# A change to a kernel

A Trainium2 kernel in raw Bass. Each change is traced through the code before it is run; then its result is given, and at the end why.

## The inputs

From the reference program:

~~~python
D_MODEL = 1024
BATCH = 1
SEQ = 1024
DEPTH = 2
DEC_BATCH = 8
DEC_SEQ = 8
PAST_LEN = 512
PAGE_SIZE = 128
N_MIXERS = 2
N_GDN = (DEPTH + 1) // 2
N_NSA = DEPTH // 2
GDN_HEADS = 8
GDN_DK = 128
GDN_DV = 128
GDN_CONV = 4
GDN_CHUNK = 64
GDN_QKV = GDN_HEADS * (2 * GDN_DK + GDN_DV)
GDN_IN = GDN_QKV + GDN_HEADS * GDN_DV + 2 * GDN_HEADS
NSA_HEADS = 16
NSA_KV_GROUPS = 2
NSA_HPG = NSA_HEADS // NSA_KV_GROUPS
NSA_DH = 64
NSA_KV_DIM = NSA_KV_GROUPS * NSA_DH
CMP_LEN = 32
CMP_STRIDE = 16
CMP_HID = 256
SEL_BLOCK = 64
SEL_TOP = 16
WINDOW = 512
Q_BLOCK = 128
NSA_IN = NSA_HEADS * NSA_DH + 6 * NSA_KV_DIM + 3 * NSA_HEADS
D_FF = ((-(-8 * D_MODEL // 3) + 255) // 256) * 256
RMS_EPS = 1e-6
L2_EPS = 1e-6
NEG_BIG = -1e30
kernel_name = 'hybrid_gdn_nsa_decoder_step'
~~~

The reference program's inputs, by name, type and shape:

~~~text
x_prompt: float32 [1, 1024, 1024]
x_sample: float32 [8, 8, 1024]
cache_nsa_kv: float32 [1, 40, 128, 4, 2, 64]
cache_nsa_win: float32 [1, 8, 512, 2, 2, 64]
state_gdn: float32 [1, 8, 8, 128, 128]
state_gdn_conv: float32 [1, 8, 3, 3072]
page_table: int32 [8, 4]
norm1_w: float32 [2, 1024]
norm2_w: float32 [2, 1024]
final_norm_w: float32 [1024]
gdn_w_in: float32 [1, 1024, 4112]
gdn_conv_w: float32 [1, 4, 3072]
gdn_A_log: float32 [1, 8]
gdn_dt_bias: float32 [1, 8]
gdn_norm_w: float32 [1, 128]
gdn_w_out: float32 [1, 1024, 1024]
nsa_w_in: float32 [1, 1024, 1840]
nsa_pe_k: float32 [1, 32, 64]
nsa_pe_v: float32 [1, 32, 64]
nsa_cmp_w1_k: float32 [1, 2048, 256]
nsa_cmp_w2_k: float32 [1, 256, 64]
nsa_cmp_w1_v: float32 [1, 2048, 256]
nsa_cmp_w2_v: float32 [1, 256, 64]
nsa_w_out: float32 [1, 1024, 1024]
ffn_w_in: float32 [2, 1024, 5632]
ffn_w_out: float32 [2, 2816, 1024]
~~~

## The kernel

This version passes the check below. Parts that the changes do not touch are left out, as marked.

~~~python
from contextlib import ExitStack
import numpy as np
import concourse.bass as bass
from concourse import mybir
F32 = mybir.dt.float32
I32 = mybir.dt.int32
ALU = mybir.AluOpType
ACT = mybir.ActivationFunctionType
AX = mybir.AxisListType
ds = bass.ds
P = 128
D = 1024
KD = D // P
TP = 1024
NB, TS = 8, 8
NS = NB * TS
NT = TP + NS
# ... lines 18 to 20 left out
PAST = 512
# ... lines 22 to 34 left out
def const_table():
    cols = []
    def add(name, a):
        a = np.asarray(a, np.float32)
        full = np.zeros((P, a.shape[1]), np.float32)
        full[:a.shape[0]] = a
        CONST[name] = (sum(c.shape[1] for c in cols), a.shape[1])
        cols.append(full)
    i = np.arange(P)[:, None]
    j = np.arange(P)[None, :]
    add("ident", i == j)
    add("ones", np.ones((P, P)))
    add("eps", np.full((P, 1), EPS))
    add("eps_dk", np.full((P, 1), EPS * P))
    add("one", np.ones((P, 1)))
    add("upper", i <= j)
    add("strict", i > j)
    i8, j8 = i[:NS], j[:, :NS]
    same = (i8 // TS) == (j8 // TS)
    add("upper_s", same & (i8 <= j8))
# ... lines 55 to 60 stand in the diff
            add(f"mt{s}", m.T)
    i32 = np.arange(P)[:, None] % 32
    j32 = np.arange(32)[None, :]
    def lower_block(s):
        return (j32 // (2 * s) == i32 // (2 * s)) & (j32 // s % 2 == 1) & (i32 // s % 2 == 0)
# ... lines 66 to 69 left out
    add("causal_add", np.where(j <= i, 0, NEG))
    add("far_add", np.where(j >= i, 0, NEG))
    n = np.arange(64)[None, :]
    for qt in range(TP // P):
        add(f"cmp_add{qt}", np.where(16 * n + 31 <= qt * P + i, 0, NEG)[:, :NCMP])
    add("row_has_cmp", i >= 31)
    t = i % TS
    k8 = np.arange(TS)[None, :]
# ... lines 78 to 85 left out
def open_core(nc, ctx, io):
# ... lines 87 to 91 left out
    def sb(name, cols):
        return ctx.enter_context(nc.sbuf_tensor(name, [P, cols], F32))
# ... lines 94 to 107 left out
    c.ps = ctx.enter_context(nc.psum_tensor("ps", [P, 4096], F32))
# ... lines 109 to 112 left out
def const(c, name):
    o, w = CONST[name]
    return c.ct[:, o:o + w]
def take(c, cols):
    a = c.work[:, c.at:c.at + cols]
    c.at += cols
    assert c.at <= c.W, c.at
    return a
# ... lines 121 to 133 left out
def sems(nc, ctx, c, *names):
    c.n += 1
    new = [nc.alloc_semaphore(f"{n}_{c.n}") for n in names]
    c.open_sems += new
    return new
# ... lines 139 to 152 left out
SUB = HT // 2
# ... lines 154 to 164 left out
        mm = pe.matmul(bank(c, b + n)[:, 0:SUB], const(c, "ones"), p.sq[:, o:o + SUB], start=False, stop=True)
# ... lines 166 to 190 left out
class OutWeights:
    def __init__(self, c, hk, bufs, tokens, pu):
# ... lines 193 to 196 left out
        self.gl, self.ul, self.uh, self.gh = [sems(c.nc, None, c, *[f"{name}_loaded{n}" for n in range(2)]) for name in
# ... lines 198 to 219 left out
def out_stage(c, ow, src, npc, rhs, loaded, p, after=None, back=(), first_back=None, late_back=None, arrived=(), carried=None, kept=()):
    nc = c.nc
    hk = ow.hk
    STEPS, PAIRS = 8, 4
# ... lines 224 to 240 left out
    with ExitStack() as ctx:
        pd, cp, u2, x11, x22a, x22b, x12, x21, t1, t2, t3, t4, s1, s2, s3, s4, pa, sqd, added, summed, root, inv = sems(
# ... lines 243 to 245 left out
        with nc.Block() as block:
            @block.sync
            def _(sp):
# ... lines 249 to 259 left out
                def load_in_turn(n):
                    sp.wait_ge(pd, done(n - 1, 1))
                    sp.wait_ge(s2, n)
# ... lines 263 to 271 left out
                def load_set(n):
                    if n >= 2:
                        if n - 2 >= F:
                            sp.wait_ge(pd, done(n - 2, 1))
                        sp.wait_ge(s2, n - 1)
# ... lines 277 to 591 left out
    f.wb, f.s1, f.s2, f.s4, slots = [], [], [], [], []
# ... lines 593 to 598 left out
    f.p1, f.u2, f.u3 = [[take(c, SUB) for _ in range(2)] for _ in range(3)]
# ... lines 600 to 639 left out
def quad_weights(f):
    W, E = f.W, f.E
# ... lines 642 to 651 left out
def ffn_stages(c, layer, pre, before, which, after):
# ... lines 653 to 687 left out
    p1, u2, u3 = temps[0:2], temps[2:4], temps[4:6]
# ... lines 689 to 693 left out
    with ExitStack() as ctx:
# ... lines 695 to 707 left out
        with nc.Block() as block:
# ... lines 709 to 766 left out
            def _(pe):
# ... lines 768 to 770 left out
                def product(a, n, w, t, first):
                    for k in range(HK):
                        ins = pe.matmul(acc(a, n), w[:, k, :], t[:, k, a * SUB:(a + 1) * SUB], start=(first and k == 0), stop=(k == HK - 1),
                                        skip_group_check=True)
# ... lines 775 to 869 left out
            def _(dve):
# ... lines 871 to 903 left out
                def one_level(a, n):
                    if n == 1:
                        dve.wait_ge(mm1, 7 * a + 2)
                        dve.wait_ge(av1, 3 * a + 1)
                        dve.tensor_tensor(u2[a], p1[a], acc(a, 1), ALU.add).then_inc(dv1, 1)
                    elif n == 2:
                        dve.wait_ge(mm1, 7 * a + 3)
                        dve.wait_ge(dv1, 5 * a + 1)
                        dve.tensor_tensor(u3[a], u2[a], acc(a, 2), ALU.add).then_inc(dv1, 1)
# ... lines 913 to 916 left out
                    elif n == 4:
                        dve.wait_ge(mm1, 7 * a + 6)
                        dve.tensor_tensor(hid_at(1, 0, a), u2[a], acc(a, 2), ALU.add).then_inc(dv1, 1)
                    else:
                        dve.wait_ge(mm1, 7 * a + 7)
                        dve.tensor_tensor(hid_at(1, 1, a), u2[a], acc(a, 3), ALU.add).then_inc(dv1, 1)
# ... lines 923 to 962 left out
                def add(into, a, b):
                    dve.tensor_tensor(X(into), X(a), X(b), ALU.add).then_inc(oa, 1)
# ... lines 965 to 1004 left out
            def _(pool):
                def mix():
# ... lines 1007 to 1009 left out
                    pool.tensor_tensor(f.s1[1], u[:, lo, :], u[:, hi, :], ALU.add).then_inc(wmix, 1)
                    pool.wait_ge(wmix, 1)
                    pool.tensor_tensor(f.s2[1], f.s1[1], g[:, lo, :], ALU.subtract).then_inc(wmix, 1)
                    pool.tensor_tensor(u[:, lo, :], g[:, lo, :], u[:, lo, :], ALU.subtract).then_inc(wmix, 1)
                    pool.wait_ge(wmix, 2)
                    pool.tensor_tensor(f.s4[1], g[:, hi, :], f.s2[1], ALU.subtract).then_inc(wmix, 1)
                def part(a):
                    pool.wait_ge(dv1, 5 * a + 4)
                    pool.wait_ge(av1, 3 * a + 2)
                    pool.tensor_tensor(hid_at(1, 0, a), hid_at(1, 0, a), p1[a], ALU.mult).then_inc(pv1, 1)
# ... lines 1020 to 1044 left out
                            ins = pool.tensor_tensor(w["s1"][:, x], w["ul"][:, x], w["uh"][:, x], ALU.add)
                        elif n == 2:
                            ins = pool.tensor_tensor(w["s2"][:, x], w["s1"][:, x], w["gl"][:, x], ALU.subtract)
# ... lines 1048 to 1138 left out
NPAR = 6 * 9
# ... lines 1140 to 1144 left out
C = 32
STEPS = [("p1", 0), ("p1", 1), ("p2", 0), ("p2", 1)]
for _l in range(NL):
    STEPS.append(("P", _l))
    if _l in S_AT:
        STEPS.append(("sP", S_AT.index(_l)))
    STEPS.append(("Y", _l))
# ... lines 1152 to 1158 stand in the diff
E_SQ = [E_V[2] + 2 * UNIT + m + 1 for m in range(3)]
E_SK = [E_SQ[2] + m + 1 for m in range(3)]
E_Z = [E_V[2] + UNIT, E_V[2] + 2 * UNIT, E_SK[2] + UNIT]
# ... lines 1162 to 1169 stand in the diff
    done = 0
    for n, s in enumerate(STEPS[:-1]):
        done += fill_count(s)
        if done >= count:
            return n
    return len(STEPS) - 1
def fill_through(*step):
    return sum(fill_count(s) for s in STEPS[:STEPS.index(step) + 1])
TAPS = [[fill_through("P", l) for l in (1, 2, 3, 4)],
        [fill_through("Y", 5)] * 2 + [fill_through("u", 0), fill_through("u", 1)],
        [E_V[2], E_V[2] + 2, fill_through("u", 4), fill_through("u", 5)]]
class Turn:
    def __init__(self, parts, more):
        self.left = sorted(parts, key=lambda e: e[0]) if more else []
    def before(self, *step):
        while self.left and step_of(self.left[0][0]) <= STEPS.index(step):
            self.left.pop(0)[1]()
class Group:
    def __init__(self, n, r, o, c0, up, banks):
        self.n, self.r, self.o, self.c0, self.up = n, r, o, c0, up
        self.X, self.Y, self.Z = [512 * b for b in banks]
def gdn_stage(c):
# ... lines 1192 to 1194 left out
    rq = [take(c, NT) for _ in range(2)]
    yT = take(c, HG * NT)
    qT, kT, vT, zT = [take(c, NT) for _ in range(4)]
    nxt_at = c.at
    nxt = [take(c, NT) for _ in range(4)]
# ... lines 1200 to 1206 stand in the diff
    eg, gb, e2, lt, ml, x, xt, pp = [c.xTf[:, n * NT:(n + 1) * NT] for n in range(8)]
# ... lines 1208 to 1214 stand in the diff
    squares_out = c.work[:, 2 * D:3 * D]
    cv = c.work[0:24, nxt_at:nxt_at + QKV]
    vec1, vec2 = us[0:41, :], us2_[0:96, :]
    at = [0]
    def temp(n):
# ... lines 1220 to 1245 left out
    gs = Group(1, NS, TP, 8, "upper_s", (0, 5, 2))
    PAIR = (g0, g1)
    A, B, Dp, E0, E1, S = g0.X, g0.Y, g0.Z, g1.X, g1.Y, g1.Z
# ... lines 1249 to 1252 left out
    def blk(a, g, k, height=None):
        return a[0:(height or g.r), g.o + k * g.r:g.o + (k + 1) * g.r]
    def tok(a, g, k):
        return a[0:g.r, (g.c0 + k) * P:(g.c0 + k + 1) * P]
    def ps(base, g, k, height=None, width=None):
# ... lines 1258 to 1317 left out
    back = sems(nc, None, c, "residual0_back", "residual1_back", "residual2_back")
    (st_,) = sems(nc, None, c, "conv_stored")
    def rows_bank(l):
        return bank(c, PJ + l % 2)
    with ExitStack() as ctx:
        names = ["parked", "states_loaded", "states_stored", "state_out", "rows_loaded"] + [f"w{j}_loaded" for j in range(2)]
        (parked, s0l, sns, sto, gl, *wl) = sems(nc, ctx, c, *names)
        (made, taken, hist, conv, sil, sqd, rooted, nconv, kq, vz, vt) = sems(
            nc, ctx, c, "unit_projected", "unit_taken", "history_set", "conv_done", "activated", "squared",
            "root_ready", "conv_rows_kept", "key_query_ready", "gate_ready", "values_ready")
        (p1, a1, egr, e2d, e2r, ltr, xrd, p2, zfree, scaled) = sems(
            nc, ctx, c, "turned_products", "tail_keys", "decays_from_start", "differences", "decays", "l_ready", "x_begun",
            "query_key", "scores_kept", "keys_scaled")
        (pr, psr, yr, xr, mlr, lce, x64d, xtdd, z32) = sems(
            nc, ctx, c, "p_product", "p_copied", "y_products", "x_updated", "l_masked", "l_blocks_kept", "half_diagonal",
            "turned_diagonal", "turned_quarters")
        (s1, sa1, sbv, s2, sltr, sx, sxrd, spr, spsr, syr, sxr, smlr, sscaled) = sems(
# ... lines 1335 to 1342 stand in the diff
            "first_half_kept", "second_half_kept", "vectors_turned", "vectors_kept", "squares_summed", "rooted_tokens", "inverted_tokens",
            "scales_spread", "tile_normed", "conv_rows_turned", "conv_kept", "gate_product", "gate_product_kept", "zeroed", "gates_turned",
            "gate_vector_step", "gate_scalar_step", "gate_sums", "gate_rows_turned", "gate_rows_kept", "gate_rows_stored")
        ctr, cev = sems(nc, ctx, c, "conv_group_turned", "conv_group_kept")
        (ahl0, ahl1, ahm, ahk, ahw) = sems(
            nc, ctx, c, "ahead_loaded0", "ahead_loaded1", "ahead_product", "ahead_kept", "ahead_mixed")
        ahl = (ahl0, ahl1)
        (oc, osq, oss, ort, yd, dc, pc, first_step, du) = sems(
            nc, ctx, c, "o_copied", "o_squared", "o_summed", "o_rooted", "y_done", "vector_chain", "params_copied", "first_conv_chain",
            "decays_used")
        with nc.Block() as block:
            @block.sync
            def _(sp):
# ... lines 1356 to 1372 left out
                sp.dma_start(s0.rearrange("p (b v) -> p b v", b=NB), io["state_gdn"][0][:, 0].rearrange("b k v -> k b v")).then_inc(s0l, 16)
# ... lines 1374 to 1378 left out
                sp.dma_start(gb, c.gate_rows[0, 0:1, 0:NT].to_broadcast([P, NT])).then_inc(gl, 16)
                sp.dma_start(bb, c.gate_rows[1, 0:1, 0:NT].to_broadcast([P, NT])).then_inc(gl, 16)
# ... lines 1381 to 1386 left out
                def head(i, more, later):
# ... lines 1388 to 1390 left out
                    if more:
                        reload(0, P + 2 * D)
                        sp.wait_ge(sx, i + 1)
                        sp.dma_start(gb, c.gate_rows[0, ds(i + 1, 1), 0:NT].to_broadcast([P, NT])).then_inc(gl, 16)
                        sp.dma_start(bb, c.gate_rows[1, ds(i + 1, 1), 0:NT].to_broadcast([P, NT])).then_inc(gl, 16)
# ... lines 1396 to 1402 left out
                    sp.wait_ge(sn2, i + 2)
                    sp.dma_start(io["out7"][0][:, ds(i, 1)].rearrange("b o k v -> k (b o) v"),
                                 sn.rearrange("p (b v) -> p b v", b=NB)).then_inc(sns, 16)
# ... lines 1406 to 1432 left out
                sp.wait_ge(sscaled, HG)
                sp.dma_start(c.xTf[:, 0:2 * NT], park[:, 0:2 * NT]).then_inc(back[0], 16)
                sp.wait_ge(o2, HG)
# ... lines 1436 to 1441 left out
            def _(pe):
# ... lines 1443 to 1452 left out
                def turn_vectors():
                    pe.wait_ge(vl, 80)
                    pe.transpose(bank(c, 7)[:, 0:41], vec1, const(c, "ident")[0:41, 0:41])
                    pe.transpose(bank(c, 7)[:, 64:160], vec2, const(c, "ident")[0:96, 0:96]).then_inc(vtr, 1)
# ... lines 1457 to 1483 left out
                        mm = pe.transpose(bank(c, 0)[0:height(t), 16 * t:16 * t + 16], gate_in[:, tile_cols(t)], const(c, "ident")[0:16, 0:16])
# ... lines 1485 to 1498 left out
                def alone():
                    pe.nop(nofuse=True)
# ... lines 1501 to 1548 left out
                def head(i, more):
                    ahead = stream(i + 1, False) if more else out_ahead()
                    def fill(*step):
                        if not more and step[0] == "P":
                            turn_conv_group(step[1])
                        if not more and STEPS.index(step) <= STEPS.index(("Y", NL - 1)):
                            return
                        for _ in range(fill_count(step)):
                            next(ahead, None)
                    for gi, g in enumerate(PAIR):
                        fill("p1", gi)
                        if gi == 0:
                            pe.wait_ge(sn2, i + 1)
# ... lines 1562 to 1567 left out
                            pe.transpose(ps(g.Z, g, k, width=P), blk(kT, g, k, P), const(c, "ident"))
# ... lines 1569 to 1571 left out
                            mm = pe.transpose(ps(g.X, g, k, width=P), blk(vT, g, k, P), const(c, "ident"))
                        mm.then_inc(p1, 1)
                    for gi, g in enumerate(PAIR):
# ... lines 1575 to 1581 left out
                        mm.then_inc(p2, 1)
                    for l in range(NL):
# ... lines 1584 to 1594 left out
                        if l in S_AT:
                            sample_p(i, S_AT.index(l), fill)
                        fill("Y", l)
# ... lines 1598 to 1601 left out
                        alone()
                        y_products(l)
                        if l == 0:
                            sample_turned(i, fill)
                        elif l == 1:
                            sample_products(i, fill)
                        elif l in S_AT:
                            sample_y(i, S_AT.index(l), fill)
                    recurrence(i, fill)
                    fill("o2")
# ... lines 1612 to 1628 stand in the diff
                    pe.wait_ge(osq, i + 1)
                    for (o, n), a in zip(CH, proj_acc(c, 3)):
                        mm = pe.matmul(a, const(c, "ones"), osq_[:, o:o + n], start=True, stop=True)
                    mm.then_inc(oss, 1)
                def p_products(l):
                    out = bank(c, 1)
                    for n in range(NC):
# ... lines 1636 to 1638 left out
                        elif l == NLC:
                            for r in (0, 2):
                                o = n * P + (r + 1) * C
                                mm = pe.matmul(tile32(out, r + 1, n), lt[r * C:(r + 1) * C, o:o + C], tile32(xc, r, n), start=True, stop=True)
                        else:
                            mm = pe.matmul(out[2 * C:, n * 2 * C:(n + 1) * 2 * C], lt[0:2 * C, n * P + 2 * C:(n + 1) * P],
# ... lines 1645 to 1672 left out
                def sample_turned(i, fill):
# ... lines 1674 to 1676 left out
                    pe.transpose(ps(gs.Z, gs, 0, width=P), blk(kT, gs, 0, P), const(c, "ident"))
                    pe.transpose(ps(gs.Y, gs, 0, width=P), blk(vT, gs, 0, P), const(c, "ident")).then_inc(s1, 1)
                def sample_products(i, fill):
# ... lines 1680 to 1684 left out
                    pe.matmul(ps(gs.Y, gs, 0), blk(kT, gs, 0, P), blk(qT, gs, 0, P), start=True, stop=True).then_inc(s2, 1)
                def sample_p(i, l, fill):
# ... lines 1687 to 1694 left out
                    pe.matmul(ps(gs.Z, gs, 0), sml[0:NS, :] if l else blk(ml, gs, 0), blk(x, gs, 0), start=True, stop=True).then_inc(spr, 1)
                def sample_y(i, l, fill):
# ... lines 1697 to 1700 left out
                    pe.matmul(ps(gs.Y, gs, 0), blk(a, gs, 0), blk(b, gs, 0), start=True, stop=True).then_inc(syr, 1)
                def recurrence(i, fill):
                    for k in range(NC):
                        g = PAIR[k // 4]
                        out = ps(E0 if k < 4 else E1, g, k % 4)
                        if k:
# ... lines 1707 to 1710 left out
                            pe.matmul(c.ps[:, A:A + P], blk(kT, g, k % 4), st[(k - 1) % 2], start=True, stop=True).then_inc(ksr, 1)
                            pe.matmul(out, st[(k - 1) % 2], blk(qT, g, k % 4), start=True, stop=False)
                        fill("u", k)
# ... lines 1714 to 1717 left out
                        pe.matmul(c.ps[:, B:B + P], xtd[:, k * P:(k + 1) * P], tok(bv, g, k % 4), start=True, stop=True,
                                  skip_group_check=True).then_inc(ur, 1)
                        fill("dS", k)
                        pe.wait_ge(usr, i * 8 + k + 1)
                        pe.matmul(out, us, blk(e2, g, k % 4), start=(k == 0), stop=True)
                        pe.matmul(c.ps[:, Dp:Dp + P], tok(kt, g, k % 4), us, start=True, stop=True,
# ... lines 1724 to 1743 stand in the diff
                for n, t in enumerate(order):
                    turn_tile(n, t)
                    if n == 0:
                        turn_vectors()
                    else:
# ... lines 1749 to 1771 left out
            def _(act):
# ... lines 1773 to 1784 left out
                def keep_half(n, t):
                    act.wait_ge(tr, 2 * n + 1)
                    act.activation(c.xT[:, 0:4, tile_cols(t)], turned(n, t, 0), ACT.Copy).then_inc(xc0, 1)
# ... lines 1788 to 1798 left out
                def take_unit(n, j, m, peeled):
# ... lines 1800 to 1803 left out
                    if j == 3:
                        act.activation(nxt[3][:, o:o + cnt], acc, ACT.Copy).then_inc(taken, 1)
# ... lines 1806 to 1813 left out
                    if m < 2:
                        act.activation(into[:, 3 + o:3 + o + cnt], acc, ACT.Copy).then_inc(taken, 1)
                        return
                    act.activation(into[:, 3 + o:3 + TP], acc[:, 0:TP - o], ACT.Copy)
                    act.activation(sview(into, 3, TS), acc[:, TP - o:].rearrange("p (b t) -> p b t", b=NB), ACT.Copy).then_inc(taken, 1)
# ... lines 1819 to 1821 left out
                def values(n, peeled):
                    act.wait_ge(conv, n * 3 + 3)
                    if not peeled:
                        act.wait_ge(s1, n)
# ... lines 1826 to 1846 left out
                def keep_ahead(j):
                    act.wait_ge(ahm, j + 1)
                    act.activation(kept[j // 2][j % 2], ahead_acc(j), ACT.Copy).then_inc(ahk, 1)
                def decays(n):
                    act.wait_ge(gl, n * 32 + 32)
                    act.wait_ge(e2d, n + 1)
                    act.activation(e2, e2, ACT.Exp).then_inc(e2r, 1)
                    act.wait_ge(pc, n + 1)
                    act.activation(eg, gb, ACT.Exp).then_inc(egr, 1)
                def head(i, more):
# ... lines 1857 to 1865 left out
                    turn = Turn(events, True)
                    for gi, g in enumerate(PAIR):
                        turn.before("p1", gi)
                        act.wait_ge(p1, i * 2 + gi + 1)
# ... lines 1870 to 1876 left out
                    for l in range(NL):
# ... lines 1878 to 1884 left out
                        if l < NLC:
                            act.activation(ppc, bank(c, 1)[:, 0:NC * C], ACT.Copy).then_inc(psr, 1)
                        elif l == NLC:
                            for r in (1, 3):
                                mm = act.activation(pp32[r * C:(r + 1) * C, :], bank(c, 1)[r * C:(r + 1) * C, 0:NC * C], ACT.Copy, scale=-1.0)
                            mm.then_inc(psr, 1)
                        else:
                            act.activation(pp64, bank(c, 1)[2 * C:, :], ACT.Copy, scale=-1.0).then_inc(psr, 1)
                        if not more:
                            act.wait_ge(ctr, l + 1)
                            act.activation(conv_rows[0:27, 512 * l:512 * (l + 1)], rows_bank(l)[0:27, :], ACT.Copy).then_inc(cev, 1)
                        if l in S_AT:
                            turn.before("sP", S_AT.index(l))
                            act.wait_ge(spr, i * 2 + S_AT.index(l) + 1)
                            act.activation(blk(pp, gs, 0), ps(gs.Z, gs, 0), ACT.Copy).then_inc(spsr, 1)
                        if l == 0:
# ... lines 1901 to 1906 stand in the diff
                        act.wait_ge(ur, i * 8 + k + 1)
                        act.activation(us, c.ps[:, B:B + P], ACT.Copy).then_inc(usr, 1)
                        turn.before("dS", k)
# ... lines 1910 to 1916 stand in the diff
                            act.activation(us2_[0:NS, :], c.ps[0:NS, S:S + P], ACT.Copy).then_inc(us2, 1)
                    act.wait_ge(dsr, i * 8 + 8)
                    act.activation(osq_[:, 0:512], c.ps[:, E0:E0 + 512], ACT.Square)
                    act.activation(osq_[:, 512:TP], c.ps[:, E1:E1 + 512], ACT.Square)
                    act.activation(oS[:, 0:512], c.ps[:, E0:E0 + 512], ACT.Copy)
                    act.activation(oS[:, 512:TP], c.ps[:, E1:E1 + 512], ACT.Copy).then_inc(oc, 1)
                    turn.before("o2")
                    if not more:
                        gate(i)
                    act.wait_ge(o2, i + 1)
                    act.activation(eb, c.ps[:, Dp:Dp + NB], ACT.Exp).then_inc(oc2, 1)
                    act.activation(osq_[:, TP:NT], c.ps[:, S:S + NS], ACT.Square)
                    act.activation(oS[:, TP:NT], c.ps[:, S:S + NS], ACT.Copy).then_inc(osq, 1)
                    if more:
                        decays(i + 1)
                    turn.before("oss")
                    act.wait_ge(oss, i + 1)
# ... lines 1934 to 1942 left out
                for m in range(3):
                    act.wait_ge(gpr, m + 1)
                    act.activation(gate_in[:, CH[m][0]:CH[m][0] + CH[m][1]], bank(c, (6, 7, 5)[m])[0:16, 0:CH[m][1]], ACT.Copy).then_inc(gcp, 1)
# ... lines 1946 to 1970 left out
            def _(dve):
                dve.sem_inc(sn2, 1)
# ... lines 1973 to 2057 left out
                def normed(n, j):
                    dve.wait_ge(rooted, n * 2 + 2 - j)
                    dve.tensor_tensor((qT, kT)[j], nxt[j], rq[j], ALU.mult).then_inc(kq, 1)
                def differences(n, settle, first=False):
# ... lines 2062 to 2069 left out
                    dve.tensor_scalar(e2, e2, 0.0, None, ALU.min).then_inc(e2d, 1)
                def head(i, more):
# ... lines 2072 to 2076 left out
                    turn = Turn([(TAPS[j][t], lambda j=j, t=t: conv_tap(i + 1, j, t, settle)) for j in range(3) for t in range(4)], more)
                    for gi, g in enumerate(PAIR):
                        turn.before("p1", gi)
                        dve.wait_ge(p1, i * 2 + gi + 1)
# ... lines 2081 to 2084 left out
                        dve.tensor_tensor(grp(lt, g), grp(lt, g), grp(bb, g), ALU.mult).then_inc(ltr, 1)
# ... lines 2086 to 2092 left out
                    for gi, g in enumerate(PAIR):
                        turn.before("p2", gi)
                        dve.wait_ge(p2, i * 2 + gi + 1)
                        dve.tensor_tensor(grp(e2, g), psg(g.Z, g), grp(e2, g), ALU.mult).then_inc(zfree, 1)
                    def update(l):
# ... lines 2098 to 2104 left out
                        elif l == NLC:
                            dve.tensor_copy(below64(), tiles32(bank(c, 4)[:, 0:NC * C], 1)).then_inc(xr, 1)
# ... lines 2107 to 2109 left out
                        else:
                            dve.tensor_copy(xtd[0:2 * C, :].rearrange("p (n f) -> p n f", n=NC)[:, :, 2 * C:],
                                            bank(c, 4)[0:2 * C, :].rearrange("p (n f) -> p n f", n=NC)).then_inc(xr, 1)
                    def scale(g, up):
                        dve.wait_ge(egr, i + 1)
                        dve.tensor_tensor(cols(kT, g, P), cols(kT, g, P), cols(eg, g, P), ALU.mult)
                        dve.tensor_tensor(cols(qT, g, P), cols(qT, g, P), cols(eg, g, P), ALU.mult).then_inc(up, 1)
                    for l in range(NL):
                        turn.before("Y", l)
                        update(l)
                        if l == 0:
                            turn.before("s1")
                            dve.wait_ge(s1, i + 1)
                            dve.tensor_scalar(tok(bv, gs, 0), ps(gs.Y, gs, 0, width=P), par(BETA, 8, NS), None, ALU.mult).then_inc(sbv, 1)
# ... lines 2124 to 2127 left out
                        elif l == 1:
                            turn.before("s2")
                            dve.wait_ge(s2, i + 1)
# ... lines 2131 to 2134 left out
                            settle(dve.tensor_tensor(blk(xt, gs, 0), const(c, "ident")[0:NS, 0:NS], blk(xt, gs, 0), ALU.subtract))
                            dve.transpose(blk(x, gs, 0), blk(xt, gs, 0)).then_inc(sxrd, 1)
                            settle(dve.tensor_tensor(blk(e2, gs, 0), blk(e2, gs, 0), const(c, "upper_s")[0:NS, :], ALU.mult))
                            dve.tensor_tensor(blk(e2, gs, 0), ps(gs.Y, gs, 0), blk(e2, gs, 0), ALU.mult).then_inc(sx, 1)
                        elif l == 2:
                            scale(g1, scaled)
                        elif l in S_AT:
                            turn.before("sY", S_AT.index(l))
                            dve.wait_ge(syr, i * 2 + S_AT.index(l) + 1)
                            if l == S_AT[0]:
                                settle(dve.tensor_tensor(blk(x, gs, 0), blk(x, gs, 0), ps(gs.Y, gs, 0), ALU.subtract))
                                dve.transpose(blk(xt, gs, 0), blk(x, gs, 0)).then_inc(sxr, 1)
                            else:
                                dve.tensor_tensor(blk(xt, gs, 0), blk(xt, gs, 0), ps(gs.Y, gs, 0), ALU.subtract).then_inc(sxr, 1)
                            dve.wait_ge(sxr, i * 2 + S_AT.index(l) + 1)
                            if l == S_AT[1]:
                                scale(gs, sscaled)
                    for k in range(NC):
                        gk = PAIR[k // 4]
                        if k:
                            turn.before("kS", k)
                            dve.wait_ge(ksr, i * 7 + k)
                            dve.scalar_tensor_tensor(out=tok(bv, gk, k % 4), in0=c.ps[:, A:A + P], scalar=par(NBETA, k, P),
                                                     in1=tok(bv, gk, k % 4), op0=ALU.mult, op1=ALU.add).then_inc(rr, 1)
                        turn.before("dS", k)
                        dve.wait_ge(dsr, i * 8 + k + 1)
                        if k == 0:
                            dve.wait_ge(sto, i * 16 + 1)
                            dve.tensor_copy(st[0], c.ps[:, Dp:Dp + P]).then_inc(str_, 1)
                        else:
# ... lines 2165 to 2181 stand in the diff
                        normed(i + 1, 1)
                        differences(i + 1, settle)
                    dve.wait_ge(oc2, i + 1)
                    for b in range(NB):
                        ins = dve.scalar_tensor_tensor(out=sn[:, b * P:(b + 1) * P], in0=s0[:, b * P:(b + 1) * P], scalar=eb[:, b:b + 1],
                                                       in1=c.ps[:, A + P * b:A + P * b + P], op0=ALU.mult, op1=ALU.add)
                    ins.then_inc(sn2, 1)
                    if more:
                        normed(i + 1, 0)
                    turn.before("oss")
# ... lines 2192 to 2226 left out
            def _(pool):
# ... lines 2228 to 2235 left out
                def conv_edges(n, j, peeled):
# ... lines 2237 to 2247 left out
                    pool.tensor_copy(c.newconv[:, ds(tile * 27 + 3, 24)].rearrange("p (b r) -> p b r", b=NB),
                                     sview(of, TS, 3)).then_inc(nconv, 1)
                def head(i, more):
                    turn = Turn([(E[2], lambda j=j: conv_edges(i + 1, j, False)) for j, E in ((0, E_Q), (1, E_K), (2, E_V))], more)
# ... lines 2252 to 2258 left out
                    turn.before("P", 2)
                    pool.wait_ge(sltr, i + 1)
                    for a, s_ in zip((blk(ml, gs, 0), sml[0:NS, :]), S_LEVELS):
                        pool.tensor_tensor(a, blk(lt, gs, 0), const(c, f"mt{s_}")[0:NS, 0:NS], ALU.mult).then_inc(smlr, 1)
                    pool.wait_ge(xr, i * NL + NLC)
                    pool.wait_ge(smlr, i * 2 + 2)
                    pool.nop(nofuse=True)
                    for n, r in enumerate((2, 3, 0, 1)):
                        if n:
                            pool.wait_ge(xtdd, i * 4 + n)
                            pool.nop(nofuse=True)
# ... lines 2270 to 2275 stand in the diff
                    turn.before("o2")
                    if not more:
                        for n in range(AHEAD):
                            if n == 2:
                                pool.wait_ge(kq, 2 * HG)
# ... lines 2281 to 2296 left out
def final_stage(c, before):
# ... lines 2298 to 2301 left out
    with ExitStack() as ctx:
        tr, ev, st_, normed, summed, root, inv = sems(nc, ctx, c, "turned", "evacuated", "rows_stored", "normed", "squares_summed", "rooted",
                                                      "inverted")
        with nc.Block() as block:
            @block.tensor
            def _(pe):
                square_sum(c, pe, before, 1, 6).then_inc(summed, 1)
                for n, (t, k) in enumerate(jobs):
# ... lines 2310 to 2314 left out
                    pe.transpose(bank(c, n % 6)[0:r, 0:P], c.xn[:, k, t * P:t * P + r], const(c, "ident")).then_inc(tr, 1)
# ... lines 2316 to 2319 left out
            def _(act):
                act.wait_ge(summed, 1)
                root_of(c, act, before, 1, 6).then_inc(root, 1)
                for n, (t, k) in enumerate(jobs):
                    act.wait_ge(tr, n + 1)
                    r = P if t < 8 else NS
                    act.activation(rows[0:r, t, k * P:(k + 1) * P], bank(c, n % 6)[0:r, 0:P], ACT.Copy).then_inc(ev, 1)
# ... lines 2327 to 2341 left out
    a.qT = a.qTf.rearrange("p (k t) -> p k t", k=HG)
# ... lines 2343 to 2360 left out
def nsa_first_weights(c):
    wb, wg = nsa_weights(c)
    sem = sems(c.nc, None, c, "query_w0_loaded", "query_w1_loaded", "gate_w_loaded")
# ... lines 2364 to 2370 left out
def nsa_project(c, a, pre, before):
# ... lines 2372 to 2378 left out
    wb, s1, s2, s4 = [], [], [], []
# ... lines 2380 to 2387 left out
    p1, u2, u3 = [[take(c, SUB) for _ in range(2)] for _ in range(3)]
# ... lines 2389 to 2410 left out
    with ExitStack() as ctx:
        mm0, mm1, free0, free1, normed, summed, root, inv, parked, mixed = sems(
            nc, ctx, c, "tile0_done", "tile1_done", "tile0_taken", "tile1_taken", "normed", "squares_summed", "rooted", "inverted",
            "residual_parked", "tokens_mixed")
        pw0, pw1, wmix, mm, av, dv, gm, gd, tr, kv, ka, gk, gst, st = sems(
# ... lines 2416 to 2418 left out
        with nc.Block() as block:
            @block.sync
            def _(sp):
# ... lines 2422 to 2433 left out
                sp.dma_start(io["out5"][0].rearrange("b r k g d -> b r (k g d)")[:, 0:PAST - TS],
                             io["cache_nsa_win"][0].rearrange("b r k g d -> b r (k g d)")[:, TS:PAST]).then_inc(st, 16)
# ... lines 2436 to 2447 left out
                for b in range(NB):
                    sp.dma_start(io["out5"][0, b].rearrange("r k g d -> r (k g d)")[PAST - TS:PAST],
                                 a.rows[b * TS:(b + 1) * TS, 8, 512:768]).then_inc(st, 16)
# ... lines 2451 to 2453 left out
            def _(pe):
# ... lines 2455 to 2465 left out
                def product(x, n, w, t, first):
                    for k in range(HK):
                        ins = pe.matmul(acc(x, n), w[:, k, :], t[:, k, x * SUB:(x + 1) * SUB], start=(first and k == 0), stop=(k == HK - 1),
                                        skip_group_check=True)
# ... lines 2470 to 2600 left out
def compress_stage(c, a):
# ... lines 2602 to 2619 left out
    with ExitStack() as ctx:
# ... lines 2621 to 2626 left out
        with nc.Block() as block:
            def fetch_pages(eng, kind, mine, landed):
                for q in range(4):
                    if kind:
                        eng.wait_ge(tr, 5 + 2 * q)
                    for n in mine:
                        hf, slot = n % 2, 4 * q + n // 2
# ... lines 2634 to 2782 left out
def prompt_attention(c, a, samples):
# ... lines 2784 to 2853 left out
    with ExitStack() as ctx:
# ... lines 2855 to 2860 left out
        with nc.Block() as block:
# ... lines 2862 to 2874 left out
            def _(pe):
# ... lines 2876 to 2881 left out
                def scores(k):
                    t, kind, i = steps[k]
                    if kind == "c":
                        for g in range(2):
                            bank_free(k, g)
                            for x in range(2):
                                pe.matmul(scores_at(k, g)[:, x * 4 * NCMP:(x + 1) * 4 * NCMP], ident_low, cmp_low[x], start=(x == 0), stop=False,
                                          skip_group_check=True)
                        pe.nop(nofuse=True)
                        for i in range(QT):
                            for g in range(2):
                                r = slice(g * DH, (g + 1) * DH)
                                mm = pe.matmul(scores_at(k, g)[:, i * NCMP:(i + 1) * NCMP],
                                               a.qTf[r, t * NT + i * P:t * NT + (i + 1) * P], a.kc[r, 0:NCMP], start=False, stop=True,
                                               skip_group_check=True)
# ... lines 2897 to 3013 left out
                dve.tensor_copy(ident_low, const(c, "ident"))
# ... lines 3015 to 3086 left out
def sample_attention(c, a, first_weights, samples):
# ... lines 3088 to 3091 left out
    kT = take(c, 2 * PAST)
# ... lines 3093 to 3106 left out
    with ExitStack() as ctx:
# ... lines 3108 to 3111 left out
        with nc.Block() as block:
# ... lines 3113 to 3134 left out
            def _(pe):
# ... lines 3136 to 3162 left out
                def turn(b, x):
# ... lines 3164 to 3381 left out
~~~

## The check

Each version is built for the chip and then run in the instruction-level simulator with its race detector on. The run must end, and the outputs must be finite and agree with the reference within bounds. A version can fail by a data race, a semaphore race, a deadlock, NaN or inf, wrong values, a read of memory that it has not written, or a refusal by the build. The simulator fills memory that was never written with NaN and refuses most reads of bytes that still belong to an earlier tile.

## Change 1, to the kernel above

~~~diff
--- before.py
+++ after.py
@@ -55,6 +55,8 @@
     add("strict_s", same & (i8 > j8))
     add("same_s", same)
     add("batch_s", (i8 // TS) == np.arange(NB)[None, :])
+    add("batch4_s", (i8 // TS) % 4 == np.arange(4)[None, :])
+    add("batch4_c", np.broadcast_to((np.arange(32)[None, :] // TS == np.arange(4)[:, None]).reshape(1, 128), (P, 128)))
     for s in (1, 2, 4, 8, 16, 32, 64):
         m = (i // (2 * s) == j // (2 * s)) & (i // s % 2 == 1) & (j // s % 2 == 0)
         if s <= 4:
@@ -1152,7 +1154,7 @@
     STEPS += {0: [("s1",)], 1: [("s2",)], S_AT[0]: [("sY", 0)], S_AT[1]: [("sY", 1)]}.get(_l, [])
 for _k in range(NC):
     STEPS += [("kS", _k)] * (_k > 0) + [("u", _k), ("dS", _k)]
-    STEPS += {1: [("kss",)], 3: [("kst2",)], 5: [("u2",)]}.get(_k, [])
+    STEPS += {1: [("kss",)], 5: [("u2",)]}.get(_k, [])
 STEPS += [("o2",), ("o2s",), ("oss",)]
 UNIT = KD
 E_Q, E_K, E_V = [[(3 * j + m + 1) * UNIT for m in range(3)] for j in range(3)]
@@ -1162,8 +1164,8 @@
 U_Z, U_SQ, U_SK = (9, 10, 17), 11, 14
 UNITS_A_HEAD = 18
 TILE_END = (3, 6, 9, 18)
-FILL = {"p1": 5, "p2": 5, "P": 2, "Y": 2, "sP": 1, "sY": 1, "s1": 1, "s2": 1, "kS": 2, "u": 1, "dS": 2,
-        "kss": 2, "kst2": 2, "u2": 2, "o2": 2, "o2s": 2, "oss": 0, ("P", 0): 6}
+FILL = {"p1": 6, "p2": 5, "P": 2, "Y": 2, "sP": 1, "sY": 1, "s1": 1, "s2": 1, "kS": 2, "u": 1, "dS": 2,
+        "kss": 2, "u2": 2, "o2": 2, "o2s": 2, "oss": 0, ("P", 0): 6}
 def fill_count(step):
     return next(FILL[k] for k in (step, step[0]) if k in FILL)
 def step_of(count):
@@ -1200,7 +1202,7 @@
     cin = [take(c, 3 + TP + NB * (3 + TS)) for _ in range(2)]
     s0 = take(c, NB * P)
     bb = take(c, NT)
-    parh, st0, st1, us, us2_, kst, cw, eb = take(c, NPAR), take(c, P), take(c, P), take(c, P), take(c, P), take(c, NS), take(c, 12), take(c, NB)
+    parh, st0, st1, us, us2_, cw, eb = take(c, NPAR), take(c, P), take(c, P), take(c, P), take(c, P), take(c, 12), take(c, NB)
     kt, bv, warm = take(c, 9 * P), take(c, 9 * P), take(c, 1)
     xtc, ltc, xtd, x64, sml = take(c, NC * C), take(c, NC * C), take(c, TP), take(c, NC * 2 * C), take(c, NS)
     assert c.at <= c.tail, c.at
@@ -1208,7 +1210,8 @@
     xc, mlc = x[:, 0:NC * C], [ml[:, l * NC * C:(l + 1) * NC * C] for l in range(NLC)]
     ppc, pp64, pp32 = pp[:, 0:NC * C], pp[2 * C:, 256:256 + NC * 2 * C], pp[:, 768:768 + NC * C]
     oS, osq_ = x, xt
-    sn, um = lt[:, 0:NB * P], ml[:, 0:NB * P]
+    by_batch = [xt[:, n * NB * C:(n + 1) * NB * C] for n in range(2)]
+    sn, um = lt[:, 0:NB * P], ml[0:NS, 0:4 * P]
     order = [NC] + list(range(NC))
     rows = [yT[:, t * D:(t + 1) * D] for t in range(NC)] + [kt[0:NS, 0:D]]
     ssum, rts, inv9, junk1 = kt[:, D:D + 9], kt[:, D + 9:D + 18], kt[:, D + 18:D + 27], kt[:, D + 27:D + 28]
@@ -1335,8 +1338,8 @@
             nc, ctx, c, "s_turned", "s_tail_keys", "s_values", "s_products", "s_l_ready", "s_scores", "s_x_begun", "s_p_product",
             "s_p_copied", "s_y_product", "s_x_updated", "s_l_masked", "s_keys_scaled")
         (ksr, rr, ur, usr, dsr, str_) = sems(nc, ctx, c, "key_state", "rhs_ready", "u_product", "u_copied", "state_product", "state_ready")
-        (kss, kstc, kst2, rs, u2, us2, um2, o2, oc2, sn2) = sems(
-            nc, ctx, c, "s_key_state", "s_copied", "s_turned_back", "s_rhs", "s_u", "s_u_copied", "s_u_spread", "s_out", "s_decay", "s_states")
+        (kss, kstc, ktm, rs, u2, us2, um2, o2, oc2, sn2) = sems(
+            nc, ctx, c, "s_key_query_state", "s_query_state_kept", "s_by_batch", "s_rhs", "s_u", "s_u_copied", "s_u_spread", "s_out", "s_decay", "s_states")
         xl = sems(nc, ctx, c, *[f"tokens{t}_loaded" for t in range(9)])
         (early, late, vl, gil, cvl, tr, xc0, xc1, vtr, vk, sqs, rtd, ivd, bcd, xnd, cvt, cvk, gpr, gcp, z, pm, step, a1g, pg, rtn, rk, rst) = sems(
             nc, ctx, c, "early_consts_loaded", "consts_loaded", "vectors_loaded", "gate_inputs", "conv_rows_loaded", "half_tile_turned",
@@ -1612,17 +1615,13 @@
                     pe.wait_ge(us2, i + 1)
                     pe.wait_ge(str_, i * 8 + 8)
                     alone()
-                    pe.matmul(c.ps[:, S:S + NS], us2_[0:NS, :], blk(e2, gs, 0), start=True, stop=False, skip_group_check=True)
+                    pe.matmul(c.ps[:, S:S + NS], us2_, e2[:, TP:NT], start=True, stop=True)
                     pe.matmul(c.ps[:, Dp:Dp + NB], par(LOGA, 8, NS).to_broadcast([NS, P]), const(c, "batch_s")[0:NS, :], start=True, stop=True).then_inc(du, 1)
-                    for b in range(NB):
-                        if b == NB // 2:
-                            fill("o2s")
-                        pe.matmul(c.ps[:, S + TS * b:S + TS * b + TS], s0[:, b * P:(b + 1) * P],
-                                  qT[:, TP + TS * b:TP + TS * b + TS], start=False, stop=(b == NB - 1), skip_group_check=True)
+                    fill("o2s")
                     pe.wait_ge(um2, i + 1)
                     for hf in range(2):
-                        mm = pe.matmul(c.ps[:, A + 512 * hf:A + 512 * hf + 512], tok(kt, gs, 0), um[0:NS, 512 * hf:512 * hf + 512],
-                                       start=True, stop=True)
+                        r = slice(hf * C, (hf + 1) * C)
+                        mm = pe.matmul(c.ps[:, A + 512 * hf:A + 512 * hf + 512], kt[r, 8 * P:9 * P], um[r, :], start=True, stop=True)
                     mm.then_inc(o2, 1)
                     for _ in ahead:
                         pass
@@ -1724,20 +1723,20 @@
                                   skip_group_check=True).then_inc(dsr, 1)
                         if k == 1:
                             fill("kss")
-                            pe.wait_ge(sscaled, i + 1)
+                            pe.wait_ge(ktm, i * 4 + 4)
                             pe.wait_ge(s0l, i * 16 + 16)
-                            for b in range(NB):
-                                mm = pe.matmul(c.ps[:, S + TS * b:S + TS * b + TS], s0[:, b * P:(b + 1) * P],
-                                               kT[:, TP + TS * b:TP + TS * b + TS], start=True, stop=True)
+                            alone()
+                            for j in range(4):
+                                for q in range(2):
+                                    for hf in range(2):
+                                        b, o = 4 * hf + j, (2 * q + hf) * C
+                                        mm = pe.matmul(c.ps[o:o + C, S:S + P], by_batch[q][:, b * C:(b + 1) * C], s0[:, b * P:(b + 1) * P],
+                                                       start=(j == 0), stop=(j == 3), skip_group_check=True)
                             mm.then_inc(kss, 1)
-                        elif k == 3:
-                            fill("kst2")
-                            pe.wait_ge(kstc, i + 1)
-                            alone()
-                            pe.transpose(c.ps[0:NS, S:S + P], kst, const(c, "ident")).then_inc(kst2, 1)
                         elif k == 5:
                             fill("u2")
                             pe.wait_ge(rs, i + 1)
+                            pe.wait_ge(kstc, i + 1)
                             alone()
                             pe.matmul(c.ps[0:NS, S:S + P], blk(xt, gs, 0), tok(bv, gs, 0), start=True, stop=True).then_inc(u2, 1)
                 pe.wait_ge(early, 16)
@@ -1901,6 +1900,7 @@
                             turn.before("s1")
                             act.wait_ge(s1, i + 1)
                             act.activation(tok(kt, gs, 0), ps(gs.Z, gs, 0, width=P), ACT.Copy, scale=par(TAIL, 8, NS)).then_inc(sa1, 1)
+                            act.activation(e2[NS:, TP:NT], const(c, "ident")[NS:, NS:], ACT.Copy)
                     for k in range(NC):
                         if k >= 6:
                             turn.before("u", k)
@@ -1910,7 +1910,7 @@
                         if k == 1:
                             turn.before("kss")
                             act.wait_ge(kss, i + 1)
-                            act.activation(kst, c.ps[:, S:S + NS], ACT.Copy).then_inc(kstc, 1)
+                            act.activation(us2_[NS:, :], c.ps[NS:, S:S + P], ACT.Copy).then_inc(kstc, 1)
                         elif k == 5:
                             turn.before("u2")
                             act.wait_ge(u2, i + 1)
@@ -2165,17 +2165,17 @@
                             dve.wait_ge(str_, i * 8 + k)
                             dve.scalar_tensor_tensor(out=st[k % 2], in0=st[(k - 1) % 2], scalar=par(ETOT, k, P),
                                                      in1=c.ps[:, Dp:Dp + P], op0=ALU.mult, op1=ALU.add).then_inc(str_, 1)
-                        if k == 3:
-                            turn.before("kst2")
-                            dve.wait_ge(kst2, i + 1)
+                        if k == 1:
+                            turn.before("kss")
+                            dve.wait_ge(kss, i + 1)
                             dve.scalar_tensor_tensor(out=tok(bv, gs, 0), in0=c.ps[0:NS, S:S + P], scalar=par(NBETA, 8, NS),
                                                      in1=tok(bv, gs, 0), op0=ALU.mult, op1=ALU.add).then_inc(rs, 1)
                         elif k == 5:
                             turn.before("u2")
                             dve.wait_ge(us2, i + 1)
-                            dve.tensor_tensor(um[0:NS, :].rearrange("p (b v) -> p b v", b=NB),
-                                              us2_[0:NS, :].rearrange("p (o v) -> p o v", o=1).to_broadcast([NS, NB, P]),
-                                              const(c, "batch_s")[0:NS, :].rearrange("p (b o) -> p b o", o=1).to_broadcast([NS, NB, P]),
+                            dve.tensor_tensor(um.rearrange("p (b v) -> p b v", b=4),
+                                              us2_[0:NS, :].rearrange("p (o v) -> p o v", o=1).to_broadcast([NS, 4, P]),
+                                              const(c, "batch4_s")[0:NS, :].rearrange("p (b o) -> p b o", o=1).to_broadcast([NS, 4, P]),
                                               ALU.mult).then_inc(um2, 1)
                     turn.before("o2")
                     if more:
@@ -2270,6 +2270,13 @@
                         pool.tensor_copy(dense32(xtd, r, r), tiles32(xtc, r)).then_inc(xtdd, 1)
                     pool.wait_ge(xtdd, i * 4 + 4)
                     pool.nop(nofuse=True)
+                    pool.wait_ge(sscaled, i + 1)
+                    for a, t in zip(by_batch, (kT, qT)):
+                        for hf in range(2):
+                            o = TP + hf * C
+                            pool.tensor_tensor(a[:, hf * 4 * C:(hf + 1) * 4 * C].rearrange("p (b t) -> p b t", b=4),
+                                               t[:, o:o + C].rearrange("p (o t) -> p o t", o=1).to_broadcast([P, 4, C]),
+                                               const(c, "batch4_c").rearrange("p (b t) -> p b t", b=4), ALU.mult).then_inc(ktm, 1)
                     turn.before("Y", NL - 1)
                     for k in range(NC):
                         turn.before("dS", k)
~~~

### Trace

1. Hunks in order.
- Constants gain `batch4_s` [64,4] and `batch4_c` [128,128].
- STEPS loses `kst2`; FILL p1 goes 5 to 6.
- `kst` (64 columns) is dropped.
- `by_batch` names xt[:,0:256] and xt[:,256:512]; `um` becomes ml[0:64,0:512].
- Semaphore `kst2` becomes `ktm`.
- PE's final sample block: one K=128 product into S, and two 32-row products into A and A+512.
- PE at k==1: 16 products into four quadrants of bank S. The k==3 transpose goes, and k==5 gains a wait on kstc.
- ACT writes an identity into e2[64:,TP:NT], and us2_[64:] at k==1.
- DVE moves its rhs step from k==3 to k==1, and narrows um.
- Pool builds by_batch and increments ktm four times a head.

2. Is the algebra of the k==1 products right? Pool writes a[:, hf*128:(hf+1)*128] as [P,4,32], the 32 tokens of half hf times (t//8==j). Block b=4*hf+j therefore lies at columns 32b and keeps batch b's eight tokens. PE reads `by_batch[q][:, b*C:(b+1)*C]` with s0 block b. First trip j=0,q=0,hf=0: b=0, rows 0:32. Middle j=2,q=0,hf=1: b=6, rows 32:64. Last j=3,q=1,hf=1: b=7, rows 96:128. The sum over j gives each token its own batch's state product: keys in rows 0:64, queries in 64:128. Both agree with the removed products, transposed.

3. Four accumulation groups are open in one bank. Does one `start` clear another's bits? The Trainium skill's PSUM page says first_mm clears the bank times the quadrants written. Each output is exactly one quadrant (0, 32, 64 or 96), so the groups are independent. All use full K, so they are column tiles, not different row tiles.

4. Order into by_batch. Pool waits `sscaled >= i+1`, which DVE raises on the qT scaling, queued after the kT scaling, so both operands are scaled. PE waits `ktm >= i*4+4`; 2 operands by 2 halves is 4 increments. Head 0 needs 4 and head 7 needs 32, from one producer. The later overwrite is osq_ on ACT after `dsr >= i*8+8`, which PE posts after the k==1 products. The earlier readers of osq_ (the oss product) lie before the PE results that DVE awaits in the next head. blk(xt,gs,0) lies at columns 1024 and up, disjoint from 0:512. Left-out lines could use xt[:,0:512]; the printed ones use only xtc and xtd for the pair.

5. kT and qT next change in normed(i+1), after DVE has waited kss, itself after ktm. Pool's reads are covered.

6. Can Pool's new wait close a cycle? It stands before `turn.before("Y", NL-1)`, which may hold conv_edges(i+1,1) at E_K[2]=48. Fill totals: p1 6,12; p2 17,22; P0 28; Y0 30; s1 31; P1 33; Y1 35; s2 36; P2 38; Y2 40; so 48 falls at P4 or Y4. These edges are therefore now held until sscaled. DVE's first key tap is at fill_through("Y",5), run at its `turn.before("Y", 5)`. Six levels follow from the 512-column conv rows. If S_AT[1] is 4, the scale precedes that tap and no cycle exists. If S_AT[1] were 5, the tap would come first, and a tap waiting on the edges would hang. S_AT's line is left out, as is the tap's wait. The printed lines leave this open without showing a cycle.

7. Earlier Pool duties: the xtdd copies precede the new wait, so PE's level 4 and 5 products do not need Pool to pass it. The query edges (24, step P0) were popped by `turn.before("P", 2)`. At k==1 PE waits ktm, DVE and ACT wait kss; Pool needs neither. No cycle there.

8. FILL change. Total up to o2s: 56 through Y5, 94 with the kS/u/dS steps, then kss, u2, o2, o2s give 102; before it was 54+38+6+4=102. E_Z[2]=94+8=102 still fits. Only steps before the old kst2 shift, by at most two units. Unit 17 now falls in p2,0 and may need the tile of unit 8 taken, an event of p1,1, already passed. Value tile 0 ends at 56, now step Y5; query taps end at P4, so DVE has run them by Y4. Turn callers name no removed step: DVE's `kst2` call became `kss`.

9. Bank S after kss. ACT reads partitions 64:128 while DVE may read 0:64. Two engines in one bank at once, but in different quadrants, which the PSUM page measures as clean. PE's u2 product waits both `rs` and `kstc`, so neither read is overrun. The S product later waits us2, after ACT read u.

10. Is us2_ complete for the K=128 product? Rows 64:128 come from ACT at k==1, rows 0:64 at k==5; us2 is posted by the second on the same FIFO. Rows 64:96 earlier held vec2, transposed in the preamble. The next head's us2_[64:] write follows ACT's wait on `o2`, hence PE's read.

11. Is e2[64:,TP:NT] an identity when read? decays writes all of e2 by Exp on ACT, then the l==0 copy on ACT overwrites it with ident[64:,64:], [64,64]. DVE afterwards touches blk(e2,gs,0), rows 0:64. The product gives U.T@scores plus the query state transposed: [v,token], as before. The copy has no increment, but the later us2 covers it. `du` follows the product on PE, as before, for the next rewrite of e2.

12. State update. um[t,j,v] keeps (t//8)%4==j. For hf=0, rows 0:32 of kt and um fill batches 0..3 at A; for hf=1, rows 32:64 fill 4..7 at A+512. sn reads `A + P*b`, which matches. Two row tiles go to two different banks, so the row-tile collision rule is not met. Operand starts are 0 and 32 on both sides.

13. Legality: Pool operands are all SBUF, and DVE has one PSUM tensor. Shapes [P,4,32] and [64,4,128] agree. Constants grow 132 columns and what is taken from work shrinks 64; no total can be formed.

14. Weighing: sums, quadrants, counts and lifetimes close. The riskiest new access is PE's read of by_batch at k==1, closed by `pe.wait_ge(ktm, i * 4 + 4)`. The remaining doubt is Pool's sscaled wait ahead of the key edges, which would hang only if the unseen S_AT ends at 5. The forecast is a pass.

Verdict before the run: it passes the check (chance of passing: 77 in 100).

### Result

The version deadlocked.

~~~text
DeadlockException: Deadlock detected!
simulate(): machine quiescent with 18 timeline(s) still parked — deadlock:
  Core 0: ACT waits for PE, PE waits for DVE, DVE waits for ACT.
  The program has branches, so an instruction said to be still to come may never run.
  Core 0: ACT is stuck at I-2232 (Activation, kernel.py:1908): u_product_12 (Sem164) is 3 and must be >= 4. PE I-1099 (Matmult, kernel.py:1717) adds 1 on each pass of its loop, and PE is stuck in that loop at I-1187; 15 more instructions would add to it.
  Core 0: PE is stuck at I-1187 (Matmult, kernel.py:1717): rhs_ready_12 (Sem163) is 2 and must be >= 3. DVE I-2908 (TensorScalarPtr, kernel.py:2157) adds 1 on each pass of its loop, and DVE is stuck in that loop at I-2933; 13 more instructions would add to it.
  Core 0: DVE is stuck at I-2933 (EventSemaphore, just before kernel.py:2049): unit_taken_8 (Sem120) is 26 and must be >= 27. ACT I-2100 (Activation, kernel.py:1814) adds 1 on each pass of its loop, and ACT is stuck in that loop at I-2232; 17 more instructions would add to it.
  Core 0: SP is stuck at I-28884 (FusedRegOps, just before
~~~

## Trying a fix

At k=3 of head 0, ACT needs `ur` 4, PE needs `rr` 3, and DVE needs `unit_taken` 27: 18 units of the first head plus nine of the next. The ninth ends at `E_V[2]` = 72, the first value tap's count; line 2049 is left out and likely is that tap. Formerly totals ran 54 through the levels, kS3 71, u3 72, so DVE tapped at `turn.before("dS", 3)`. With `"p1": 6` they run 56, kS3 73: DVE taps before posting `rr`, while ACT, calling `turn.before("u", k)` only from k=6, takes the unit after `ur`. Step 8 missed this. One repair is to put 72 back in u3, yet keep 102. Calling ACT's turn earlier would risk its unseen events; moving kst2's two fills into dS3 restores every other step's total.

~~~diff
--- before.py
+++ after.py
@@ -1165,6 +1165,6 @@
 UNITS_A_HEAD = 18
 TILE_END = (3, 6, 9, 18)
-FILL = {"p1": 6, "p2": 5, "P": 2, "Y": 2, "sP": 1, "sY": 1, "s1": 1, "s2": 1, "kS": 2, "u": 1, "dS": 2,
-        "kss": 2, "u2": 2, "o2": 2, "o2s": 2, "oss": 0, ("P", 0): 6}
+FILL = {"p1": 5, "p2": 5, "P": 2, "Y": 2, "sP": 1, "sY": 1, "s1": 1, "s2": 1, "kS": 2, "u": 1, "dS": 2,
+        "kss": 2, "u2": 2, "o2": 2, "o2s": 2, "oss": 0, ("P", 0): 6, ("dS", 3): 4}
 def fill_count(step):
     return next(FILL[k] for k in (step, step[0]) if k in FILL)
~~~

Totals become kS3 71, u3 72, dS3 76, kS4 78, and 102 through o2s, all but dS3 as in the passing kernel. DVE then posts `rr` before the first value tap, and ACT takes the unit at dS3. `fill_count` tries the whole step first, so the new key holds. The two moved fills now precede PE's `usr` wait, but ACT posts `usr` before its dS3 turn, so no cycle shows. What remains is a second fault beyond k=3, hidden so far: the query-state block or `by_batch` lifetimes. Chance of passing: 82 in 100.

The patched version passed the check.

The pass confirms that the wait cycle is gone and that the changed sample path agrees with the reference; the patched version was not run on a chip. The second fault that the try allowed for did not show. The tap's wait and ACT's event list stand in left-out lines, so that ACT takes the ninth unit at dS3 is read from the messages and the pass. Nor did 72 have to fall exactly in u3: in dS3 it would also put the tap at `turn.before("dS", 3)`, after the `rr` of k=3. The patch cures the fault. It takes back the extra fill of each `p1` step and spends both freed fills in dS3 instead; the rest of the change stays. `E_V[2]` remains a fixed count, so another `FILL` change can move its tap again.

## Why change 1 failed

The rule comes from the code: a tap may not stand in DVE's order before a signal that ACT needs, directly or through PE, before it can take the tap's unit. Before the change DVE ran the tap only after posting the `rr` of k=3, which protected these lines. A chip would hang too: unsatisfiable waits are the first cause the Trainium skill's "Debugging Trainium Hangs" gives.

The trace in hindsight. Step 8 went wrong. It noted that steps before the old kst2 shift "by at most two units" (fills, in the code's terms), then checked z, unit 17, value tile 0 and the query taps, but never placed the value taps `[E_V[2], E_V[2] + 2, ...`. Those two are fixed counts, while the other taps follow `fill_through`, so among the taps only these can move to another step.

Carrying its own total of 56 onward gives u0 57, dS0 59, kS1 61, u1 62, dS1 64, kss 66, kS2 68, u2 69, dS2 71, kS3 73. ACT's printed `if k >= 6:` then shows that ACT has no turn between dS2 and its next wait on `ur`.

Step 14's claim that the counts close, and that only one doubt remains, rests on this omission. Step 7 asked only whether Pool closes a cycle, and the deadlock does not pass through Pool. Step 6's worry about Pool's `sscaled` wait is not this fault: the patched version keeps those lines and ran to the end.

To carry over. When a fill count or step list changes, recompute the step of every event placed by a fixed count, and check on each engine whether a wait now precedes a signal that the producer it waits for needs, directly or through another engine.
